# A change to a kernel

A Trainium2 kernel in Tile. Each change is traced through the code before it is run; then its result is given, and at the end why.

## The inputs

From the reference program:

~~~python
D_MODEL = 1024
BATCH = 1
SEQ = 512
DEPTH = 2
N_A_LAYERS = DEPTH // 2
N_B_LAYERS = DEPTH - N_A_LAYERS
HEAD_DIM = 64
RWKV_HEADS = D_MODEL // HEAD_DIM
DECAY_LORA = 64
AAA_LORA = 64
GATE_LORA = 160
ATTN_HEADS = D_MODEL // HEAD_DIM
KV_HEADS = 4
GROUP = ATTN_HEADS // KV_HEADS
WINDOW = 128
BLOCK = 128
D_FF = 2816
CONV_WIDTH = 3
RMS_EPS = 1e-6
GN_EPS = 64e-5
NEG_INF = -1e30
CHUNK = 64
Q_BLOCK = 128
N_BUCKETS = 32
MAX_DISTANCE = 128
A_HEADS = 4
A_HEAD_DIM = 64
A_V_DIM = 2 * A_HEAD_DIM
A_WIDTH = A_HEADS * A_V_DIM
B_HEADS = 8
B_HEAD_DIM = 64
B_WIDTH = B_HEADS * B_HEAD_DIM
IDX_HEADS = 8
IDX_DIM = 64
TOPK_MAX = 256
BIAS_HEADS = A_HEADS + B_HEADS
L0_WIDTH = A_WIDTH + B_WIDTH
L0_SIZES = (A_HEADS * 2 * A_HEAD_DIM, A_HEADS * 2 * A_HEAD_DIM, A_WIDTH,
            B_WIDTH, B_HEAD_DIM, B_HEAD_DIM,
            IDX_HEADS * IDX_DIM, IDX_DIM, IDX_HEADS,
            L0_WIDTH)
L0_COLS = sum(L0_SIZES)
C_HEADS = 16
C_NOPE = 64
C_ROPE = 32
C_V = 64
def setup_inputs(seed=0):
    out = dict(first_inputs(seed))
    for name, value in second_inputs(seed + 1).items():
        if name != "x":
            out[name + "_2"] = value
    return out
def setup_inputs(seed=0):
    import zlib
    import numpy as np
    out = dict(_drawn_inputs(seed))
    spreads = {}
    factors = {'w_decay1': 8.0,
     'w_decay2': 8.0,
     'sinks': 8.0,
     'conv_b': 3.357,
     'rel_bias_2': 3.871,
     'e_norm_2': 8.0,
     'e_lam_q1_2': 8.0,
     'e_lam_k1_2': 8.0,
     'e_lam_q2_2': 8.0,
     'e_lam_k2_2': 8.0,
     'e_subln_2': 8.0,
     'o_norm_2': 8.0,
     'o_q_norm_2': 8.0,
     'o_kv_norm_2': 8.0,
     'final_norm_2': 2.829}
    for name, (base, spread) in spreads.items():
        noise = np.random.default_rng([zlib.crc32(name.encode()), seed]).standard_normal(out[name].shape)
        drawn = base * np.exp(spread * noise) if base else spread * noise
        out[name] = __import__('jax').numpy.asarray(drawn.astype(out[name].dtype))
    for name, factor in factors.items():
        out[name] = (out[name] * factor).astype(out[name].dtype)
    return out
~~~

## The kernel

This version passes the check below. Parts that the changes do not touch are left out, as marked.

~~~python
import math
from contextlib import ExitStack, contextmanager
import numpy as np
import concourse.bass as bass
import concourse.tile as tile
from concourse import mybir
F32 = mybir.dt.float32
F32R = mybir.dt.float32r
AF = mybir.ActivationFunctionType
ALU = mybir.AluOpType
AX = mybir.AxisListType
PSUM = bass.MemoryType.PSUM
D = 1024
T = 512
VE = (1, 2)
KT = 8
TT = 4
# ... lines 18 to 25 left out
VEC_COLS = {}
def _vec_layout():
    at = 0
# ... lines 29 to 35 left out
    ):
        VEC_COLS[name] = (at, n)
        at += n
    return at
# ... lines 40 to 42 left out
def _ff_perm():
    idx = []
    for i in range(NF):
        idx.append(np.arange(i * 128, (i + 1) * 128))
        idx.append(FF + np.arange(i * 128, (i + 1) * 128))
# ... lines 48 to 60 left out
def _swa_perm():
    idx = []
    for gp in range(2):
        for hg in range(4):
            for e in range(2):
                head = (2 * gp + e) * 4 + hg
                idx.append(np.arange(head * 64, head * 64 + 64))
# ... lines 68 to 84 left out
def constants():
# ... lines 86 to 98 left out
    sel = np.zeros((40, 4, 128), np.float32)
    for j in range(4):
        sel[2 * j, j, :64] = 1
        sel[2 * j + 1, j, 64:] = 1
    sel[32:] = sel[:8]
    c["c_sel"] = sel.reshape(40, 512)
# ... lines 105 to 123 left out
def layout(inp):
    g = {k: np.asarray(v) for k, v in inp.items()}
# ... lines 126 to 141 left out
    for n, (at, w) in VEC_COLS.items():
        allv[:, at : at + w] = _cols(vec[n])
# ... lines 144 to 149 left out
    a["w_v"] = _tm(g["w_rkv"][0, 2], 512)
# ... lines 151 to 169 left out
    at = np.cumsum([0, 512, 512, 512, 512, 64, 64, 512, 64, 8, 1024])
    p = [w[:, at[i] : at[i + 1]] for i in range(10)]
# ... lines 172 to 196 left out
    return {k: np.ascontiguousarray(v) for k, v in a.items()}
def run(gen):
    for _ in gen:
        pass
def woven(*gens):
    live = list(gens)
# ... lines 203 to 211 left out
def interleave(*gens):
    run(woven(*gens))
def even(*gens):
    for _, _, g in sorted(((k + 0.5) / n, i, g) for i, (g, n) in enumerate(gens) for k in range(n)):
        next(g, None)
    for g, _ in gens:
        run(g)
def take(gen, n):
    for _ in range(n):
        try:
            v = next(gen)
        except StopIteration:
            return
        yield v
def chain(*gens):
    for g in gens:
        yield from g
HALF = slice(0, 64), slice(64, 128)
class Net:
# ... lines 231 to 250 left out
    def nm(self, s):
        self.n += 1
        return f"{s}_{self.n}"
    def pool(self, name, bufs=1, space=None):
        kw = {"space": space} if space is not None else {}
        return self.tc.tile_pool(name=name, bufs=bufs, **kw)
    def ps(self):
        return self.pp.tile([128, 512], F32, tag="ps", name=self.nm("ps"))
# ... lines 259 to 261 left out
    def vec(self, name, j=0, w=1):
        at = VEC_COLS[name][0] + j
        return self.vecs[:, at : at + w]
# ... lines 265 to 285 left out
    def wload(self, src, cols):
        held = self.loaded.pop((src.tensor.name, src.offset, cols), None)
        if held:
            return held
        raw = self.wp.tile([128, 1024], F32, tag="wr", name=self.nm("wr"))
        wp = self.wx if self.wat == 2 else self.wp
        self.wat = (self.wat + 1) % self.wbufs
        hi = wp.tile([128, 1024], F32R, tag="wh", name=self.nm("wh"))
        lo = wp.tile([128, 1024], F32R, tag="wl", name=self.nm("wl"))
# ... lines 295 to 304 left out
        ps = self.ps()
# ... lines 306 to 310 left out
    def dense_fm(self, src, xs, tok=slice(0, T), then=None, hook=None, early=None, begun=None):
        n = len(xs)
        ps, hi, lo, k = begun or (self.ps(), None, None, 0)
        at = 0
        while at < n:
            w = min(8, n - at) if n != 22 else min(8 if at == 0 else 7, n - at)
            if begun is None:
                hi, lo = self.wload(src[:, at * 128 : (at + w) * 128], w * 128)
            for j in range(k, w):
                c = slice(j * 128, j * 128 + 128)
                self.mm3(ps[:, tok], hi[:, c], lo[:, c], xs[at + j][0][:, tok], xs[at + j][1][:, tok], at + j == 0, at + j == n - 1)
                if hook:
                    hook()
                if early is not None and at + j == n - 6:
                    self.ahead(early, early.shape[1])
            at += w
        if then is not None and (then.tensor.name, then.offset, min(1024, then.shape[1])) not in self.loaded:
# ... lines 328 to 330 left out
    def dense_tm(self, src, xs, width, evac, tts=range(TT), load=None):
        n = len(xs)
        pss = {tt: self.ps() for tt in tts}
        step = 1024 // width
        for at in range(0, n, step):
            w = min(step, n - at)
            hi, lo = (load or self.wload)(src[:, at * width : (at + w) * width], w * width)
            for tt in tts:
                t = slice(tt * 128, tt * 128 + 128)
                for j in range(w):
                    c = slice(j * width, (j + 1) * width)
                    self.mm3(pss[tt][:, :width], xs[at + j][0][:, t], xs[at + j][1][:, t], hi[:, c], lo[:, c],
                             at + j == 0, at + j == n - 1)
                if at + w == n:
                    evac(tt, pss[tt])
                yield
    def dense_first(self, name, n=6):
# ... lines 348 to 350 left out
        pss = [self.ps() for _ in range(n)]
# ... lines 352 to 355 left out
        def part(w, j, tok):
            for m in range(n):
                c = slice(m * 128, m * 128 + 128)
                for i, (a, b) in enumerate(((0, 0), (0, 1), (1, 0))):
                    self.nc.tensor.matmul(pss[m][:, tok], w[a][:, c], xs[j][b][:, tok], start=j == 0 and i == 0 and tok.start == 0, stop=j == KT - 1 and i == 2,
                                          skip_group_check=True)
        ws = []
        for j in range(split):
            ws.append(self.wload(src[j], n * 128))
# ... lines 365 to 379 left out
        self.first = pss, rr, self.rstd_row(rr)
# ... lines 381 to 395 left out
    def rstd_a(self, acc, n, tts=range(TT)):
        nc = self.nc
        p4 = self.ps()
        for tt in tts:
            nc.tensor.matmul(p4[:, tt : tt + 1], acc[:, tt * 128 : tt * 128 + 128], self.ones[:, 0:1], start=True, stop=True)
        return self.rstd_b(p4, n, tts)
    def rstd_b(self, p4, n, tts=range(TT)):
        nc = self.nc
        a, b = tts[0], tts[-1] + 1
        rs = self.sp.tile([128, TT], F32, tag="rs", name=self.nm("rs"), bufs=2)
        nc.vector.tensor_scalar(out=rs[:, a:b], in0=p4[:, a:b], scalar1=1.0 / n, scalar2=EPS, op0=ALU.mult, op1=ALU.add)
        rr = self.sp.tile([128, TT], F32, tag="rr", name=self.nm("rr"), bufs=4)
        nc.gpsimd.tensor_tensor(out=rr[:, a:b], in0=rs[:, a:b], in1=self.mhalf[:, a:b], op=ALU.pow)
        return rr
    def rstd_row(self, rr, tts=range(TT)):
        row = self.ps()
        for tt in tts:
            self.nc.tensor.matmul(row[:, tt * 128 : tt * 128 + 128], rr[:, tt : tt + 1].to_broadcast([128, 128]), self.ident, start=True, stop=True)
# ... lines 414 to 441 left out
    def project(self, src, xs, gain, yg, nxt, whole, name):
        nc = self.nc
        acc = self.sp.tile([128, T], F32, tag="ssacc", name=self.nm("acc"), bufs=2)
        H = [slice(0, T // 2), slice(T // 2, T)]
# ... lines 446 to 448 left out
        for i, (m, tok) in enumerate(jobs):
# ... lines 450 to 469 left out
    def finish(self, f, yg, acc):
        nc = self.nc
        tok = slice(f * T // 2, (f + 1) * T // 2)
        tts = range(2 * f, 2 * f + 2)
        rr = self.rstd_a(acc, D, tts)
        yield
        row = self.rstd_row(rr, tts)
# ... lines 477 to 499 left out
    def run(self, upto=99):
        nc = self.nc
        with self.pool("const") as cp, self.pool("res") as self.rp, self.pool("xn") as self.xp, self.pool("ss") as self.sp, \
                self.pool("psum", bufs=8, space=PSUM) as self.pp, self.pool("dram", space=bass.MemoryType.DRAM) as self.dp, ExitStack() as es:
            self.cp = cp
            self.ident = cp.tile([128, 128], F32, name="ident")
            self.vecs = cp.tile([128, NVEC], F32, name="vecs")
            self.ones = cp.tile([128, 1], F32, name="ones")
            nc.vector.memset(self.ones, 1.0)
            self.mhalf = cp.tile([128, 64], F32, name="mhalf")
            nc.vector.memset(self.mhalf, -0.5)
            self.wp = es.enter_context(self.pool("w", bufs=2))
            self.wbufs, self.wat = 2, 0
            self.rwkv()
            self.wx = es.enter_context(self.pool("wx"))
            self.wbufs = 3
            self.dump("x1", self.x)
            if upto <= 1:
                return self.finish_x()
            self.ffn(0, "ng10")
            self.dump("x2", self.x)
            if upto <= 2:
                return self.finish_x()
            self.swa()
            self.dump("x3", self.x)
            if upto <= 3:
                return self.finish_x()
            self.ffn(1, "e_norm")
            self.dump("x4", self.x)
            if upto <= 4:
                return self.finish_x()
            self.diffdsa()
            self.dump("x5", self.x)
            if upto <= 5:
                return self.finish_x()
            self.mla()
    def finish_x(self):
        self.nc.sync.dma_start(out=self.out, in_=self.x)
    def rwkv(self):
        nc = self.nc
        with ExitStack() as es:
# ... lines 541 to 546 left out
            hv = kp.tile([128, 32], F32, name="hv")
            t12 = [kp.tile([128, T], F32R, tag=f"t12{i}", name=f"t12{i}") for i in range(3)]
            sel = self.sp.tile([40, 4, 128], F32R, tag="ssacc", name="sel", bufs=2)
            krT = [self.sp.tile([40, T], F32R, tag=tag, name=f"krT{hf}", bufs=bufs) for hf, (tag, bufs) in enumerate((("ssacc", 2), ("rowsb", 1)))]
            blk2 = kp.tile([128, 2], F32, name="blk2")
            nc.sync.dma_start(out=blk2, in_=self.i["c_blk2"])
            rblk = kp.tile([128, 8, 16], F32, name="rblk")
            nc.gpsimd.memset(rblk, 0.0)
            t3 = [kp.tile([128, T], F32R, name=f"t3{m}") for m in range(3)]
            rk = [kp.tile([128, 4, 2, 2, 256], F32, tag=f"rk{hf}", name=f"rk{hf}") for hf in range(2)]
            KB = [t[:].rearrange("p j a b c -> p j (a b c)").rearrange("p j (c x) -> p j c x", x=128) for t in rk]
# ... lines 558 to 560 left out
            with self.pool("rw_mix") as mp:
# ... lines 562 to 566 left out
                nc.vector.tensor_scalar(out=hv[:, :8], in0=self.vec("wd0", 0, 8), scalar1=0.5, scalar2=None, op0=ALU.mult)
                nc.vector.tensor_scalar(out=hv[:, 8:], in0=self.vec("wd0", 8, 24), scalar1=-0.5, scalar2=None, op0=ALU.mult)
                row = self.rstd_row(rr)
                for m in range(8):
                    nc.gpsimd.tensor_tensor(out=rblk[:, m, 2 * m : 2 * m + 2], in0=blk2, in1=self.vec("r_k", m).to_broadcast([128, 2]), op=ALU.mult)
# ... lines 572 to 581 left out
                pss = [self.ps() for _ in range(6)]
                for j in range(KT):
# ... lines 584 to 586 left out
                    R.append(mix(0, j))
                    hi, lo = self.wload(self.i["w_rg"][j], 768)
                    for m in range(6):
                        c = slice(m * 128, m * 128 + 128)
                        self.mm3(pss[m], hi[:, c], lo[:, c], R[j][0], R[j][1], j == 0, j == KT - 1)
                def keep_raw(n, m, ps):
                    nc.scalar.activation(rk[m // 4][:, m % 4, :, "rk".index(n)], ps[:].rearrange("p (a b) -> p a b", a=2), AF.Copy)
                Wd = []
                for m in range(KT):
                    keep_raw("r", m, pss[m] if m < 6 else self.dense_fm(self.i["w_r"][m - 6], R))
                    mix(2, m, A[m])
                    if m >= 3:
                        Wd.append(mix(1, m - 3))
                Wd += [mix(1, j) for j in range(5, KT)]
                ps = self.dense_fm(self.i["w_l1"][0], Wd)
                tmp = mp.tile([128, T], F32, tag="mt", name="t1", bufs=3)
                nc.scalar.activation(tmp, ps, AF.Tanh)
                nc.scalar.activation(t12[0], tmp, AF.Copy)
                nc.vector.tensor_tensor(out=t12[2][:64], in0=tmp[:64], in1=t12[0][:64].bitcast(F32), op=ALU.subtract)
                norms = self.rwkv_norms(mp, rk, sel, blk2, krT)
                Wa, Wg = [], []
                for m in range(KT):
                    keep_raw("k", m, self.dense_fm(self.i["w_k"][m], A))
                    Wa.append(mix(4, m))
                    if m >= 3:
                        Wg.append(mix(5, m - 3))
                    next(norms)
                ps = self.dense_fm(self.i["w_l1"][1], Wa)
                next(norms)
                Wg += [mix(5, j) for j in range(5, KT)]
                nc.scalar.activation(t12[1], ps, AF.Copy)
                nc.vector.tensor_tensor(out=t12[2][64:], in0=ps[64:], in1=t12[1][64:].bitcast(F32), op=ALU.subtract)
                for m in range(2):
                    ps = self.dense_fm(self.i["w_g1"][m], Wg)
                    if m == 0:
                        XV = self.xp.tile([128, KT, T], F32, tag="xh", name="XV")
                    for j in range(4 * m, 4 * m + 4):
                        mix(3, j, XV[:, j])
                    n = (128, 64)[m]
                    sg = mp.tile([128, T], F32, tag="mt", name="sg", bufs=3)
                    nc.scalar.activation(sg[:n], ps[:n], AF.Tanh, scale=0.5)
                    nc.vector.tensor_scalar(out=sg[:n], in0=sg[:n], scalar1=0.5, scalar2=0.5, op0=ALU.mult, op1=ALU.add)
                    if m == 0:
                        self.split(t3[0][:], t3[1][:], sg)
                    else:
                        nc.scalar.activation(t3[2][:64], sg[:64], AF.Copy)
                        nc.vector.tensor_tensor(out=t3[2][32:64], in0=sg[32:64], in1=t3[2][32:64].bitcast(F32), op=ALU.subtract)
                run(norms)
            up = es.enter_context(self.pool("rw_uv"))
            UV = [up.tile([128, 8, 512], F32, tag=f"uv{hf}", name=f"UV{hf}") for hf in range(2)]
            PRt = [[up.tile([128, 4, 2, 128], F32, tag=f"pr{hf}{tt}", name=f"PR{hf}{tt}") for tt in range(2)] for hf in range(2)]
            PRx = self.rp.tile([128, 2, 8, 2, 128], F32, tag="x", name="PRx")
            PR = [[PRt[hf][c // 2][:, :, c % 2] if c < 4 else PRx[:, c // 2 - 2, 4 * hf : 4 * hf + 4, c % 2] for c in range(8)] for hf in range(2)]
            DC = [up.tile([128, 4, 8], F32, name=f"DC{hf}") for hf in range(2)]
# ... lines 641 to 660 stand in the diff
            ARx = self.xp.tile([128, 2, 2, 2, 8, 64], F32, tag="xh", name="ARx")
            AR = [[ARt[hf][c // 2][:, c % 2] if c < 4 else ARx[:, c // 2 - 2, hf, c % 2] for c in range(8)] for hf in range(2)]
# ... lines 663 to 669 stand in the diff
                nc.sync.dma_start(out=gnp[hf], in_=self.i["gn"][:, hf * 512 : hf * 512 + 512].partition_broadcast(128))
            ypl = [[((up, f"pr{hf}{f}"), (ap, f"ar{hf}{f}")) for f in range(2)] for hf in range(2)]
            Z = [lambda hf=hf: kp.tile([128, 512], F32, tag=f"t12{hf}", name=self.nm("Z")) for hf in range(2)]
            y = [[None, None], [None, None]]
            scan = self.rwkv_scan(ap, Z, AB, AR, KB, PR, DC, UV, bon, gnp, t3, w2, ypl, y)
            run(take(scan, 12))
            with self.after(self.mark.values()):
                run(sol[1])
            run(take(scan, 4))
            w2 += [self.wload(self.i["w_g2"][hf], 1024) for hf in range(2)]
            while not next(scan):
                pass
            yg = kp.tile([128, KT, T], F32, tag="rk0", name="yg")
            W = kp.tile([128, 2, 2, 1024], F32R, tag="rk1", name="W")
            acc = self.sp.tile([128, T], F32, tag="ssacc", name="acc", bufs=2)
            def out(f):
                tok = slice(f * 256, f * 256 + 256)
                def load(m):
                    if f:
                        return self.wload(self.i["w_or"][m], 1024)
                    raw = self.wp.tile([128, 1024], F32, tag="wr", name=self.nm("wr"))
                    nc.sync.dma_start(out=raw, in_=self.i["w_or"][m])
                    self.split(W[:, m % 2, 0], W[:, m % 2, 1], raw[:])
                    return W[:, m % 2, 0], W[:, m % 2, 1]
                nxt = load(0)
                for m in range(KT):
                    ps = self.ps()[:, :256]
                    hi, lo = nxt
                    if m < KT - 1:
                        nxt = load(m + 1)
                    if f and m < 4:
                        for j in (2 * m, 2 * m + 1):
                            nc.sync.dma_start(out=self.x[:, j], in_=self.i["x"][:, j])
                    if f and m == 4:
                        self.pre_start("ng02")
                    if f and m >= 4:
                        for _ in range(2):
                            next(fin[0], None)
                    for j in range(KT):
                        c = slice(j * 128, j * 128 + 128)
                        yh, yl = y[j // 4][f]
                        self.mm3(ps, hi[:, c], lo[:, c], yh[:, j % 4], yl[:, j % 4], j == 0, j == KT - 1)
                        if j % 4 == 3:
                            yield
                    nc.scalar.activation(yg[:, m, tok], ps, AF.Copy, scale=self.vec("ng01", m))
                    if m == 0:
                        nc.scalar.activation(acc[:, tok], ps, AF.Square)
# ... lines 717 to 721 left out
            interleave((scan, 1), (out(0), 1))
            self.x = self.rp.tile([128, KT, T], F32, tag="x", name="x")
            run(out(1))
# ... lines 725 to 728 left out
    def rwkv_norms(self, mp, rk, sel, blk2, krT):
# ... lines 730 to 732 left out
        nc.scalar.activation(sel, raw, AF.Copy)
# ... lines 734 to 738 left out
        def sums(m, sq):
            for tt in range(TT):
                o = (m // 4 * 4 + tt) * 8 + 2 * (m % 4)
                nc.tensor.matmul(pn[:, o : o + 2], sq[:, tt // 2, tt % 2 * 128 : tt % 2 * 128 + 128], blk2, start=True, stop=True)
# ... lines 743 to 749 left out
        for m in range(8):
            sq = self.sp.tile([128, 2, 256], F32, tag="sssq", name=self.nm("sq"), bufs=2)
            nc.scalar.activation(sq, rk[m // 4][:, m % 4, :, 1], AF.Square, scale=self.vec("k_k", m))
# ... lines 753 to 761 left out
        for hf in range(2):
            pt = self.ps()
            for tt in range(TT):
                nc.tensor.transpose(pt[:40, tt * 128 : tt * 128 + 128], kr[:, hf * 4 + tt], self.ident)
            nc.scalar.activation(krT[hf], pt[:40], AF.Copy)
            nc.vector.tensor_tensor(out=krT[hf][32:40], in0=pt[32:40], in1=krT[hf][32:40].bitcast(F32), op=ALU.subtract)
        yield
    def rwkv_el(self, rk, KB, PRt, PRx, DC, bon, hv, t12, sel, rblk, krT):
# ... lines 770 to 772 left out
        with self.pool("rw_el") as ep:
# ... lines 774 to 776 left out
            for i in range(2):
                raw = self.wp.tile([128, 1024], F32, tag="wr", name=self.nm("l2"))
# ... lines 779 to 783 left out
                w2.append(w)
                yield
            pb = self.ps()
            items = [(m, f) for m in range(8) for f in range(2)]
            st = {}
            def tile(tag, bufs, w=W):
                return ep.tile([128, w], F32, tag=tag, name=self.nm(tag), bufs=bufs)
            def rates(i):
                m, f = items[i]
# ... lines 793 to 795 left out
                for q in range(2):
                    nc.tensor.matmul(ps[q][:, :W], w2[q][:, c], t12[q][:, tok], start=True, stop=False)
                    hi = slice(64 * q, 64 * q + 64)
                    nc.tensor.matmul(ps[q][:, :W], w2[q][hi, c], t12[2][hi, tok], start=False, stop=True)
                nc.tensor.matmul(ps[0][:, W:], sel[:, m % 4], krT[m // 4][:, tok], start=True, stop=True)
                t0, t1 = tile("th0", 2), tile("th1", 3)
                nc.scalar.activation(t0, ps[0][:, :W], AF.Tanh, bias=hv[:, m : m + 1], scale=0.5)
                nc.scalar.activation(t1, ps[1][:, :W], AF.Tanh, bias=hv[:, 8 + m : 9 + m], scale=-0.5)
                st[i] = dict(t0=t0, t1=t1, row=ps[0][:, W:], r=rk[m // 4][:, m % 4, f, 0], k=rk[m // 4][:, m % 4, f, 1])
            def decay(i):
                m, f = items[i]
# ... lines 807 to 814 left out
                nc.scalar.activation(d["t"], d["t1"], AF.Identity, scale=hv[:, 24 + m : 25 + m], bias=hv[:, 24 + m : 25 + m])
                E1 = d["E1"] = ep.tile([128, 4, 65], F32, tag="E1", name=self.nm("E1"), bufs=2)
# ... lines 817 to 820 left out
            def scaled(i):
                m, f = items[i]
# ... lines 823 to 827 left out
                if f:
                    parts = [(PRx[:, :, m], slice(0, 4))]
                else:
                    parts = [(PRt[m // 4][q][:, m % 4], slice(2 * q, 2 * q + 2)) for q in range(2)]
                for pr, cs in parts:
                    n = cs.stop - cs.start
                    dims = [list(x) for x in pr.ap[1:-2]]
                    at = lambda off, step: bass.AP(pr.tensor, pr.offset + off, [pr.ap[0]] + dims + [[step, 2], [1, 64]])
                    sh = (lambda a: a.rearrange("p (a b) t -> p a b t", b=2)) if n == 4 else (lambda a: a)
                    nc.gpsimd.tensor_tensor(out=at(0, 192), in0=sh(v3(d["r"])[:, cs]), in1=sh(E1[:, cs, 1:]), op=ALU.mult)
                    nc.gpsimd.tensor_tensor(out=at(64, 64), in0=sh(v3(d["kk"][:])[:, cs]), in1=sh(E1[:, cs, :64]), op=ALU.mult)
                d["rb"] = tile("rb", 2)
                nc.gpsimd.tensor_tensor(out=d["rb"], in0=d["r"], in1=k2, op=ALU.mult)
                nc.gpsimd.tensor_copy(DC[m // 4][:, m % 4, 4 * f : 4 * f + 4], E1[:, :, 64])
                kb = KB[m // 4][:, m % 4, 4 * f : 4 * f + 4]
# ... lines 843 to 848 left out
            def bonus(i):
                m, f = items[i]
                nc.tensor.matmul(pb[:16, f * W : f * W + W], rblk[:, m], st[i]["rb"], start=i == 0, stop=m == 7, skip_group_check=True)
            n = len(items)
# ... lines 853 to 866 left out
            for tt in range(TT):
                nc.tensor.transpose(pt[:, tt * 16 : tt * 16 + 16], pbs[:, tt * 128 : tt * 128 + 128], self.ident[:16, :16])
            for hf in range(2):
                nc.vector.tensor_copy(bon[hf], pt[:, : 16 * TT].rearrange("p (a b) -> p a b", a=TT)[:, :, 8 * hf : 8 * hf + 8])
    def rwkv_a(self, g, KB, PR, AB, AR, UV, rmask):
        nc = self.nc
        late = None
        def values(hf, ci, AK):
            pv = [self.ps(), self.ps()]
            for h in range(8):
                hc = slice(h * 64, h * 64 + 64)
                for par in range(2):
                    kr, zr = slice(64 * par, 64 * par + 64), slice(64 * (1 - par), 64 * (1 - par) + 64)
                    nc.tensor.matmul(pv[par][zr, hc], AK[kr, (h % 2) * 4 + h // 2], UV[hf][kr, 2 * ci + par, hc], start=True, stop=True)
            for par in range(2):
                zr = slice(64 * (1 - par), 64 * (1 - par) + 64)
                nc.scalar.activation(UV[hf][zr, 2 * ci + par], pv[par][zr], AF.Copy)
        AB.append(self.xp.tile([128, 2, 2, 8, 64], F32, tag=f"xl{g}", name=f"AB{g}"))
        for hf, ci in ((hf, ci) for ci in (2 * g, 2 * g + 1) for hf in range(2)):
            AK = self.sp.tile([128, 8, 64], F32, tag="ssacc", name=self.nm("AK"), bufs=2)
            for par in range(2):
                c = 2 * ci + par
                kr, zr = slice(64 * par, 64 * par + 64), slice(64 * (1 - par), 64 * (1 - par) + 64)
                rc, pc = kr, zr
                ps = [self.ps(), self.ps()]
                for j in range(4):
                    for e in range(2):
                        r = slice(64 * e, 64 * e + 64)
                        nc.tensor.matmul(ps[e][:, j * 128 : j * 128 + 128], KB[hf][r, j, c], PR[hf][c][r, j], start=True, stop=True)
                for e in range(2):
                    p3 = ps[e][:].rearrange("p (j t) -> p j t", j=4)
                    he = slice(4 * e, 4 * e + 4)
                    nc.scalar.activation(AB[g][zr, ci % 2, hf, he], p3[zr, :, pc], AF.Copy)
                    nc.vector.tensor_tensor(out=AK[kr, he], in0=p3[kr, :, pc], in1=rmask[kr, :64].unsqueeze(1).to_broadcast([64, 4, 64]), op=ALU.mult)
                    if g:
                        nc.scalar.activation(AR[hf][c][:, he], p3[:, :, rc], AF.Copy)
                    else:
                        nc.vector.tensor_tensor(out=AR[hf][c][:, he], in0=p3[:, :, rc], in1=rmask[:, 64:].unsqueeze(1).to_broadcast([128, 4, 64]), op=ALU.mult)
                if g:
                    nc.gpsimd.tensor_tensor(out=AR[hf][c], in0=AR[hf][c], in1=rmask[:, 64:].unsqueeze(1).to_broadcast([128, 8, 64]), op=ALU.mult)
                yield
            if late:
                values(*late)
            late = hf, ci, AK
            yield
        values(*late)
        yield
    def rwkv_t(self, KB, chunks):
        for c in chunks:
            for t in KB:
                pk = self.ps()
                for j in range(4):
                    self.nc.tensor.transpose(pk[:, j * 128 : j * 128 + 128], t[:, j, c], self.ident)
                self.nc.scalar.activation(t[:, :, c], pk[:].rearrange("p (j x) -> p j x", j=4), AF.Copy)
                yield
    def rwkv_solve(self, AB, g, eng):
        nc = self.nc
        AB = AB[g]
        nc.gpsimd.memset(AB[32:64, :, :, :, :32], 0.0)
        nc.gpsimd.memset(AB[96:, :, :, :, :32], 0.0)
        tags = ("wr", "wr") if eng is nc.vector else ("wh", "wl")
        M = self.wp.tile([128, 32, 32], F32, tag=tags[0], name=self.nm("M"))
        X = self.wp.tile([128, 32, 32], F32, tag=tags[1], name=self.nm("X"))
        if eng is nc.vector:
            tmp = self.sp.tile([128, T], F32, tag="rowsb", name=self.nm("tmp"))
        else:
            tmp = self.wp.tile([128, T], F32, tag="wl", name=self.nm("tmp"))
        Af = AB.rearrange("p c f h t -> p (c f h) t")
# ... lines 935 to 947 left out
        X1 = self.wp.tile([128, 32, 32], F32, tag="wr", name=self.nm("X1"))
# ... lines 949 to 955 left out
        G = self.wp.tile([128, 32, 32], F32, tag="wr", name=self.nm("G"))
        for g in range(2):
            gs = slice(16 * g, 16 * g + 16)
            ps = [self.ps(), self.ps()]
            for p in range(16):
                for i, r0 in enumerate((0, 64)):
# ... lines 962 to 964 left out
            for i, r0 in enumerate((0, 64)):
# ... lines 966 to 968 left out
        for g in range(2):
            gs = slice(16 * g, 16 * g + 16)
            ps = [self.ps(), self.ps()]
            for p in range(16):
                for i, r0 in enumerate((0, 64)):
# ... lines 974 to 976 left out
            for i, r0 in enumerate((0, 64)):
# ... lines 978 to 980 left out
    def rwkv_scan(self, ap, Zf, AB, AR, KBt, PR, DC, UV, bon, gnp, t3, w2, ypl, y):
# ... lines 982 to 989 left out
        def state_in(hf, c):
            kr, zr = rows(c)
            p = pz[hf, c] = self.ps()
            for j in range(4):
                nc.tensor.matmul(p[:, j * 128 : j * 128 + 128], PR[hf][c][:, j], S[hf][:, j], start=j == 0, stop=True, skip_group_check=True)
            Z[hf, c] = Zf[hf]()
            self.mark["v"] = nc.vector.tensor_tensor(out=Z[hf, c][zr], in0=p[zr], in1=UV[hf][zr, c], op=ALU.add)
        def solved(hf, c):
# ... lines 998 to 1000 left out
            z = Z[hf, c][zr] if c else UV[hf][zr, c]
            for h in range(8):
                mm = nc.tensor.matmul(pz[hf, c][zr, hsl[h]], AB[c // 4][zr, c // 2 % 2, hf, hA[h]], z[:, hsl[h]], start=True, stop=True, skip_group_check=True)
            self.mark["t"], self.mark["s"] = mm, nc.scalar.activation(UV[hf][zr, c], pz[hf, c][zr], AF.Copy)
        def state_out(hf, c):
# ... lines 1006 to 1010 left out
            for j in range(4):
                for e in range(2):
                    r = slice(64 * e, 64 * e + 64)
                    nc.tensor.matmul(p[r, j * 64 : j * 64 + 64], KBt[hf][:, j, c, r], UV[hf][:, c, hsl[2 * j + e]], start=c == 0, stop=True,
                                     skip_group_check=True)
            for e in range(2):
                r = slice(64 * e, 64 * e + 64)
                nc.vector.tensor_tensor(out=S[hf][r, :, r], in0=p[r, :256].rearrange("p (j i) -> p j i", j=4),
                                        in1=DC[hf][r, :, c : c + 1].to_broadcast([64, 4, 64]), op=ALU.mult)
        def output(hf, c):
            kr, zr = rows(c)
            for h in range(8):
                nc.tensor.matmul(pz[hf, c][kr, hsl[h]], AR[hf][c][:, hA[h]], UV[hf][:, c, hsl[h]], start=c == 0, stop=True, skip_group_check=True)
# ... lines 1024 to 1026 left out
            if c % 2:
                posts.append((hf, self.rwkv_post(hf, c // 2, ap, ysb[hf], UV[hf], bon[hf], gnp[hf], t3, w2, y, ypl[hf])))
# ... lines 1029 to 1067 left out
    def rwkv_post(self, hf, tt, ap, yc, UV, bon, gnp, t3, w2, y, ypl):
        nc = self.nc
        tok = slice(tt * 128, tt * 128 + 128)
# ... lines 1071 to 1084 left out
        for par in range(2):
            r = slice(64 * par, 64 * par + 64)
            nc.gpsimd.tensor_tensor(out=bv[r], in0=UV[r, 2 * tt + par].rearrange("p (h i) -> p h i", h=8),
                                    in1=bon[r, tt].unsqueeze(2).to_broadcast([64, 8, 64]), op=ALU.mult)
# ... lines 1089 to 1107 left out
        f = tt // 2
        if tt % 2 == 0:
            y[hf][f] = [pool.tile([128, 4, 256], F32R, tag=tag, name=self.nm("y")) for pool, tag in ypl[f]]
        tk = slice(tt % 2 * 128, tt % 2 * 128 + 128)
# ... lines 1112 to 1116 left out
    def ffn(self, l, nxt):
        nc = self.nc
        with self.pool("ff_hid") as hp:
            hid = self.hilo(hp, NF, "hid")
            with self.pool("ff_up") as up:
                pss, _, row = self.first
                row = self.row_sb(row)
                for i in range(NF):
                    au = []
                    for s in range(2):
                        m = 2 * i + s
                        ps = pss[m] if m < 6 else self.dense_fm(self.i["w_up"][l, m - 6], self.xs, then=self.i["w_up"][l, m - 5] if m < 2 * NF - 1 else self.i["w_down"][l, 0])
# ... lines 1129 to 1135 left out
                        au.append(t)
# ... lines 1137 to 1141 left out
    def swa(self):
        nc = self.nc
        ident = self.ident
        with self.pool("sw_a") as ap, ExitStack() as es:
# ... lines 1146 to 1148 left out
            V = ap.tile([128, TT, 256], F32, name="V")
# ... lines 1150 to 1189 left out
            def values(it):
                gp, blk = it
                k0 = 0 if blk else 1
                S = SS.pop(it)
                PT = {}
                for e in range(2):
                    for kc in range(k0, 2):
                        pt = self.ps()
                        for hg in range(4):
                            o = (kc - k0) * 128
                            nc.tensor.transpose(pt[:, hg * 128 : hg * 128 + 128], S[:, e, hg, o : o + 128], ident)
                        PT[e, kc] = op.tile([128, 512], F32, tag="PT", name=self.nm("PT"), bufs=6)
                        nc.scalar.activation(PT[e, kc], pt, AF.Copy)
                        yield
                po = self.ps()
                for kc in range(k0, 2):
                    for e in range(2):
                        g = 2 * gp + e
                        nc.tensor.matmul(po[64 * e : 64 * e + 64], V[:, blk - 1 + kc, g * 64 : g * 64 + 64], PT[e, kc], start=kc == k0, stop=kc == 1)
                    yield
                q = slice(blk * 128, blk * 128 + 128)
                oh, ol = out[gp]
                self.split(oh[:, :, q], ol[:, :, q], po[:].rearrange("p (h q) -> p h q", h=4))
                yield
# ... lines 1214 to 1229 left out
            items = [(gp, blk) for gp in range(2) for blk in range(TT)]
            with self.pool("sw_p") as pp:
                pss, rr, row = self.first
# ... lines 1233 to 1236 left out
                for m in range(2):
# ... lines 1238 to 1241 left out
                    for i in range(3 * m, 3 * m + 3):
                        query(i, pss[i], pp)
                even((self.dense_tm(self.i["w_kv"][0], xk, 256,
                                    lambda tt, ps: nc.scalar.activation(V[:, tt], ps[:, :256], AF.Copy, scale=rr[:, tt : tt + 1])), 8), (scores(items[0]), 9))
# ... lines 1246 to 1248 left out
            begun = chain(*(self.begin(self.i["w_oa"], [(out[0][0][:, j], out[0][1][:, j]) for j in range(4)], m, 4) for m in range(2)))
            for i in range(1, 9):
                live = [(values(items[i - 1]), 7)]
                if i < 8:
                    live.append((scores(items[i]), 9))
                if i < 4:
                    live.append((take(q67, 6), 6))
                if i == 4:
                    run(q67)
                    oh, ol = self.out_hilo()
                    out[1] = oh[:, :4], ol[0]
                if i > 4:
                    live.append((take(begun, 2), 2))
                even(*live)
            run(begun)
# ... lines 1264 to 1267 left out
    def submin(self, out, ps, mask, mn, first=3e38):
# ... lines 1269 to 1284 left out
    def bias_tile(self, h, pool, tag, bufs=1):
# ... lines 1286 to 1299 left out
    def diffdsa(self):
        nc = self.nc
        with self.pool("e_keep") as kp, ExitStack() as es:
# ... lines 1303 to 1306 left out
            va = kp.tile([128, TT, 512], F32, name="va")
            vb = kp.tile([128, TT, 128], F32, name="vb")
            gate = kp.tile([128, KT, T], F32, name="gate")
            sel = [None] + [kp.tile([128, 128 * (q + 1)], F32, name=f"sel{q}") for q in (1, 2, 3)]
# ... lines 1311 to 1315 left out
            with self.pool("e_p") as pp:
# ... lines 1317 to 1334 left out
                def index():
                    pt = self.ps()
                    for tt in range(TT):
                        t = slice(tt * 128, tt * 128 + 128)
                        nc.tensor.transpose(pt[:, t], vt[:, t], self.ident)
                    nc.scalar.activation(vb, pt[:].rearrange("p (a b) -> p a b", a=TT), AF.Copy)
# ... lines 1341 to 1346 left out
                    for qb in (3, 2, 1):
                        w = 128 * (qb + 1)
                        sc = sel[qb]
# ... lines 1350 to 1363 left out
                    for qb in (3, 2, 1):
                        yield from self.topk(sel[qb], sel[qb], qb)
# ... lines 1366 to 1377 left out
                run(side)
                oh, ol = None, None
                parts = self.diff_parts(ap, qa, ka, va, lam, subln, gate) + self.dsa_parts(ap, qb_, kb, vb, sel, gate)
                even((self.dense_tm(self.i["w_eva"][0], xn, 512,
                                    lambda tt, ps: nc.scalar.activation(va[:, tt], ps, AF.Copy, scale=rr[:, tt : tt + 1])), 16), parts[0][0])
            self.oh, self.ol = oh, ol = self.out_hilo()
            for i in range(len(parts)):
                live = [parts[i][1]]
                if i + 1 < len(parts):
                    live.append(parts[i + 1][0])
                if i and parts[i - 1][2]:
                    live.append(parts[i - 1][2])
# ... lines 1390 to 1393 left out
    def diff_parts(self, ap, qa, ka, va, lam, subln, gate):
        nc = self.nc
        ident = self.ident
        at = [128 * qb * (qb + 1) // 2 for qb in range(5)]
        SS, ST, PO = {}, {}, {}
        def scores(h):
# ... lines 1400 to 1402 left out
            def combine(qb):
                c = slice(at[qb], at[qb + 1])
# ... lines 1405 to 1408 left out
            for qb in range(TT):
                w = 128 * (qb + 1)
                q = slice(qb * 128, qb * 128 + 128)
                c = slice(at[qb], at[qb + 1])
# ... lines 1413 to 1424 left out
        def values(h):
            S, st = SS.pop(h), ST[h]
            po = PO[h] = self.ps()
            def turn(qb):
                pt = self.ps()
                for kc in range(qb + 1):
                    o = at[qb] + kc * 128
                    nc.tensor.transpose(pt[:, kc * 128 : kc * 128 + 128], S[:, 0, o : o + 128], ident)
                PT = self.wp.tile([128, T], F32, tag="wl", name=self.nm("PT"))
                nc.scalar.activation(PT[:, : 128 * (qb + 1)], pt[:, : 128 * (qb + 1)], AF.Copy)
                return PT
            PT = turn(0)
            yield
            for qb in range(TT):
                nxt = turn(qb + 1) if qb < 3 else None
                yield
                q = slice(qb * 128, qb * 128 + 128)
                for kc in range(qb + 1):
                    nc.tensor.matmul(po[:, q], PT[:, kc * 128 : kc * 128 + 128], va[:, kc, h * 128 : h * 128 + 128], start=kc == 0, stop=kc == qb,
                                     skip_group_check=True)
                sq = self.sp.tile([128, T], F32, tag="sssq", name=self.nm("sq"), bufs=2)
                nc.scalar.activation(sq[:, :128], po[:, q], AF.Square, scale=st[:, 2, 2 * qb : 2 * qb + 1], accum_out=st[:, 0, qb : qb + 1])
                PT = nxt
                yield
        def end(h):
# ... lines 1450 to 1458 left out
            for qb in range(TT):
# ... lines 1460 to 1464 left out
        return [((scores(h), 9), (values(h), 9), (end(h), 3)) for h in range(4)]
    def dsa_parts(self, ap, qb_, kb, vb, sel, gate):
# ... lines 1467 to 1469 left out
        def scores(n, qb):
# ... lines 1471 to 1477 left out
            def bias(i):
# ... lines 1479 to 1481 left out
                t = self.wp.tile([128, T], F32, tag="wr", name=self.nm("b2"))
                nc.gpsimd.tensor_tensor(out=t[:, :w], in0=bt, in1=sel[qb], op=ALU.add)
# ... lines 1484 to 1501 left out
        def values(qb):
            q = slice(qb * 128, qb * 128 + 128)
            S = SS.pop(qb)
            PT = {}
            def turn(kc):
                PT[kc] = self.wp.tile([128, 2, T], F32, tag="wl", name=self.nm("PT"))
                for e in range(2):
                    pt = self.ps()
                    for j in range(4):
                        nc.tensor.transpose(pt[:, j * 128 : j * 128 + 128], S[:, 4 * e + j, kc * 128 : kc * 128 + 128], ident)
                    nc.scalar.activation(PT[kc][:, e], pt, AF.Copy)
                    yield
            yield from turn(0)
            po = self.ps()
            for kc in range(qb + 1):
                if kc < qb:
                    yield from turn(kc + 1)
                for e in range(2):
                    nc.tensor.matmul(po[64 * e : 64 * e + 64], vb[:, kc, 8:72], PT[kc][:, e], start=kc == 0, stop=kc == qb)
                yield
            y = self.sp.tile([128, 4, 128], F32, tag="ssacc", name=self.nm("y"), bufs=2)
            nc.vector.tensor_tensor(out=y, in0=po[:].rearrange("p (h q) -> p h q", h=4), in1=gate[:, 4:, q], op=ALU.mult)
            self.split(self.oh[:, 4:, q], self.ol[1][:, :, q], y[:])
            yield
        return [((scores(n, qb), 9), (values(qb), 3 * qb + 4), None) for n, qb in enumerate((3, 2, 1, 0))]
    def mla(self):
        nc = self.nc
        ident = self.ident
        with self.pool("m_keep") as kp:
            gate = kp.tile([128, KT, T], F32, name="gate")
            V = kp.tile([128, TT, D], F32, name="V")
# ... lines 1533 to 1539 left out
            with self.pool("m_p") as pp:
# ... lines 1541 to 1546 left out
                pss, rr, row = self.first
# ... lines 1548 to 1551 left out
                def latent():
                    nc.vector.tensor_tensor(out=ktab, in0=ktab, in1=row, op=ALU.mult)
                    nc.vector.tensor_tensor(out=t, in0=pss[5], in1=ktab, op=ALU.mult)
                    for m in (0, 1, 2, 3, 4):
                        nc.vector.tensor_tensor(out=lat[:, m], in0=pss[m], in1=row, op=ALU.mult)
# ... lines 1557 to 1604 left out
                values = [self.dense_tm(self.i["w_ukv"][n], kl, 512,
                                        lambda tt, ps, n=n: nc.scalar.activation(V[:, tt, n * 512 : n * 512 + 512], ps, AF.Copy, scale=rrk[:, tt : tt + 1]))
                          for n in range(2)]
                even((chain(*values), 8), (chain(query(0), query(1)), 10))
            oh, ol = self.out_hilo()
            with self.pool("m_a") as ap:
                SS = {}
                at = [128 * qb * (qb + 1) // 2 for qb in range(5)]
                def scores(h):
                    qh, kh = qk.pop(h)
                    S = SS[h] = ap.tile([128, at[4]], F32, tag="S", name=self.nm("S"), bufs=4)
                    st = ap.tile([128, 3, 4], F32, tag="st", name=self.nm("st"), bufs=4)
                    def scale(qb):
                        c = slice(at[qb], at[qb + 1])
                        nc.vector.reciprocal(st[:, 2, qb : qb + 1], st[:, 1, qb : qb + 1])
                        nc.vector.tensor_scalar(out=S[:, c], in0=S[:, c], scalar1=st[:, 2, qb : qb + 1], scalar2=None, op0=ALU.mult)
                    for qb in range(TT):
                        w = 128 * (qb + 1)
                        c = slice(at[qb], at[qb + 1])
# ... lines 1624 to 1632 left out
                def values(j):
                    PT = {}
                    def turn(kc):
                        for e in range(2):
                            pt = self.ps()
                            c = slice(kc * 128, T)
                            for qb in range(kc, TT):
                                o = at[qb] + kc * 128
                                nc.tensor.transpose(pt[:, qb * 128 : qb * 128 + 128], SS[2 * j + e][:, o : o + 128], ident)
                            PT[kc, e] = ap.tile([128, T], F32, tag="PT", name=self.nm("PT"), bufs=5)
                            nc.scalar.activation(PT[kc, e][:, c], pt[:, c], AF.Copy)
                            yield
                    yield from turn(0)
                    po = self.ps()
                    for kc in range(TT):
                        if kc < 3:
                            yield from turn(kc + 1)
                        c = slice(kc * 128, T)
                        for e in range(2):
                            h = 2 * j + e
                            nc.tensor.matmul(po[64 * e : 64 * e + 64, c], V[:, kc, h * 64 : h * 64 + 64], PT[kc, e][:, c], start=kc == 0, stop=kc == 3,
                                             skip_group_check=True)
                        yield
                    y = ap.tile([128, T], F32, tag="y", name=self.nm("y"), bufs=2)
                    nc.vector.tensor_tensor(out=y, in0=po, in1=gate[:, j], op=ALU.mult)
                    self.split(oh[:, j], ol[j // 4][:, j % 4], y[:])
                    yield
                for p in range(9):
                    live = []
                    if p + 1 < 8:
                        live.append((chain(query(2 * p + 2), query(2 * p + 3)), 10))
                    if 0 <= p < 8:
                        live.append((chain(scores(2 * p), scores(2 * p + 1)), 10))
                    if 0 <= p - 1:
                        live.append((values(p - 1), 13))
                    even(*live)
            self.final([(oh[:, j], ol[j // 4][:, j % 4]) for j in range(KT)])
    def final(self, xs):
        nc = self.nc
        acc = self.sp.tile([128, T], F32, tag="ssacc", name=self.nm("acc"), bufs=2)
        H = [slice(0, T // 2), slice(T // 2, T)]
        jobs = [(m, slice(0, T)) for m in range(4)] + [(m, H[f]) for f in range(2) for m in range(4, KT)]
        with self.pool("fin") as fp:
            def end(f):
                tok, tts = H[f], range(2 * f, 2 * f + 2)
                rr = self.rstd_a(acc, D, tts)
                yield
                row = self.rstd_row(rr, tts)
# ... lines 1681 to 1687 left out
            for i, (m, tok) in enumerate(jobs):
# ... lines 1689 to 1692 left out
            run(fin[0])
            run(fin[1])
def emit(tc, ins, out, dbg=None, upto=99):
    Net(tc, ins, out, dbg).run(upto)
def kernel(**inputs):
# ... lines 1698 to 1701 left out
    ins = {n: nc.dram_tensor("in_" + n, a.shape, mybir.dt.from_np(a.dtype), kind="ExternalInput").ap() for n, a in arrays.items()}
# ... lines 1703 to 1705 left out
    r = run_bass_kernel_spmd(nc, [{"in_" + n: a for n, a in arrays.items()}], core_ids=[0])
    y = np.asarray(r.results[0]["out_y"])
    return np.ascontiguousarray(y.transpose(1, 0, 2).reshape(D, T).T)[None]
~~~

## The check

Each version is built for the chip and then run in the instruction-level simulator with its race detector on. The run must end, and the outputs must be finite and agree with the reference within bounds. A version can fail by a data race, a semaphore race, a deadlock, NaN or inf, wrong values, a read of memory that it has not written, or a refusal by the build. The simulator fills memory that was never written with NaN and refuses most reads of bytes that still belong to an earlier tile. Tile gives a tile its slot at its first write; tiles of one tag take their slots in the order in which the code first writes them, while other ready work may be reordered; a deadlock over slots is found when the kernel is built.

## Change 1, to the kernel above

~~~diff
--- before.py
+++ after.py
@@ -641,20 +641,24 @@
             bon = [up.tile([128, TT, 8], F32, name=f"bon{hf}") for hf in range(2)]
             rmask = up.tile([128, 128], F32, name="rmask")
             nc.sync.dma_start(out=rmask, in_=self.i["c_rmask"])
-            def values(hf, tts, tags):
-                pss = {tt: self.ps() for tt in tts}
-                for at in range(0, KT, 2):
-                    w = self.wp.tile([128, 1024], F32, tag=tags[at // 2 % len(tags)], name=self.nm("wv"))
-                    nc.sync.dma_start(out=w, in_=self.i["w_v"][hf, :, at * 512 : at * 512 + 1024])
-                    for tt, ps in pss.items():
+            wv = {}
+            def values(hf, tts):
+                if hf not in wv:
+                    wv[hf] = []
+                    for q, tag in enumerate((("wr", "wr", "wh", "wl"), ("wh", "wl", "wh", "wl"))[hf]):
+                        wv[hf].append(self.wp.tile([128, 1024], F32, tag=tag, name=self.nm("wv")))
+                        nc.sync.dma_start(out=wv[hf][q], in_=self.i["w_v"][hf, :, q * 1024 : q * 1024 + 1024])
+                for tt in tts:
+                    ps = self.ps()
+                    for q in range(4):
                         for j in range(2):
-                            nc.tensor.matmul(ps, XV[:, at + j, tt * 128 : tt * 128 + 128], w[:, j * 512 : j * 512 + 512], start=at + j == 0, stop=at + j == KT - 1)
-                        if at + 2 == KT:
+                            nc.tensor.matmul(ps, XV[:, 2 * q + j, tt * 128 : tt * 128 + 128], wv[hf][q][:, j * 512 : j * 512 + 512],
+                                             start=q + j == 0, stop=q == 3 and j == 1)
+                        if q == 3:
                             nc.scalar.activation(UV[hf][:64, 2 * tt], ps[:64], AF.Copy)
                             nc.scalar.activation(UV[hf][64:, 2 * tt + 1], ps[64:], AF.Copy)
                         yield
-            early = chain(values(0, range(TT), ("wr", "wh", "wl")), values(1, range(2), ("wr", "wh", "wl")))
-            interleave((early, VE[0]), (self.rwkv_el(rk, KB, PRt, PRx, DC, bon, hv, t12, sel, rblk, krT), VE[1]))
+            interleave((chain(values(0, range(TT)), values(1, range(2))), VE[0]), (self.rwkv_el(rk, KB, PRt, PRx, DC, bon, hv, t12, sel, rblk, krT), VE[1]))
             AB = []
             ap = es.enter_context(self.pool("rw_scan"))
             ARt = [[ap.tile([128, 2, 8, 64], F32, tag=f"ar{hf}{tt}", name=f"AR{hf}{tt}") for tt in range(2)] for hf in range(2)]
@@ -663,7 +667,7 @@
             gnp = [ap.tile([128, 2, 512], F32, tag=f"gnp{hf}", name=f"gnp{hf}") for hf in range(2)]
             run(self.rwkv_a(0, KB, PR, AB, AR, UV, rmask))
             sol = [self.rwkv_solve(AB, g, (nc.vector, nc.gpsimd)[g]) for g in range(2)]
-            interleave((chain(values(1, range(2, 4), ("wh", "wl")), self.rwkv_a(1, KB, PR, AB, AR, UV, rmask), self.rwkv_t(KB, range(7))), 1), (sol[0], 2))
+            interleave((chain(values(1, range(2, 4)), self.rwkv_a(1, KB, PR, AB, AR, UV, rmask), self.rwkv_t(KB, range(7))), 1), (sol[0], 2))
             run(take(sol[1], 35))
             w2 = []
             for hf in range(2):
~~~

### Trace

1. The diff, hunk by hunk.
 - Hunk 1a: `values(hf, tts, tags)` becomes `values(hf, tts)` with a dictionary `wv`. Four `[128, 1024]` F32 tiles per `hf` are made on its first call, with tags `wr, wr, wh, wl` for hf 0 and `wh, wl, wh, wl` for hf 1, in pool `w`.
 - Hunk 1b: the loops are swapped. `tt` is outer with one `ps` tile each, and the weight quarter `q` is inner.
 - Hunk 1c: flags become `start=q + j == 0` and `stop=q == 3 and j == 1`. The UV copies sit under `q == 3`.
 - Hunk 1d: `early` is inlined into the `interleave` call with `rwkv_el`.
 - Hunk 2: the later call drops its tags and reuses `wv[1]`.

2. Indices and flags. For q=0 the DMA reads columns 0:1024, and for q=3 columns 3072:4096, which is 8 blocks of 512. The matmul pairs `XV[:, 2 * q + j]` with `wv[hf][q][:, j * 512 : ...]`. At q=0, j=0 that is block 0; at q=2, j=1 it is XV block 5 with columns 2560:3072; at q=3, j=1 it is block 7. Before, `at` was 2q, so the pairing is identical. `q + j == 0` holds only at (0,0), and the stop holds only at (3,1). Each group has its own `ps` tile and 8 matmuls of 512 fp32 columns, one bank. The sums are the old ones.

3. Operands. Both matmul operands are F32 in SBUF and the output is PSUM. The copies read PSUM on ScalarE and write F32 SBUF. Nothing here is illegal. The weight bytes are written by `dma_start(out=wv[hf][q], ...)` before any matmul in code order. `wv[1]` is filled when `values(1, range(2))` starts, so the later call finds `hf in wv` and reads the same tiles. `UV` rows: `tt` writes `2 * tt` on partitions 0-63 and `2 * tt + 1` on 64-127, unchanged.

4. Lifetimes in pool `w`. `self.wp` is opened with `bufs=2`, so each of `wr`, `wh`, `wl` has two slots. Before, a weight tile was read by all of its `tt` in one sweep of the inner loop and then was free. For hf 0, tile `at=0` was dead after 4 steps, `at=2` after 8. Now `wv[0][0]` is read at tt=0, q=0 (step 1), tt=1 (step 5), tt=2 (step 9) and tt=3 (step 13). `wv[0][1]` is last read at step 14. Both sit in `wr`, so from step 1 to step 13 both `wr` slots are taken.

5. Does anything else need `wr` in that span? In `rwkv_el`: `raw = self.wp.tile([128, 1024], F32, tag="wr", name=self.nm("l2"))`, once for each `i in range(2)`, ending each trip with `w2.append(w)` and `yield`. The fill of `raw` and the making of `w` are in omitted lines. The names and the later read `w2[q][:, c]` show that `w` is the second LoRA weight derived from `raw`.
 In the interleave the `values` chain is listed first with 1 and `rwkv_el` second with 2. The body of `woven` is omitted; its list order puts step 1 of `values` before the first `raw`. Step 1 creates and fills all four hf 0 tiles. So the `wr` order is `wv[0][0]`, `wv[0][1]`, raw0, raw1. raw0 cannot be written before `wv[0][0]` is released, which is after the matmul of step 13.

6. Is that only a delay? If step 13 can run without `rwkv_el`, the wait ends. Trips by hand:
 - Round 1: values step 1 (tt=0, q=0, first write of ps(tt0)); el makes raw0 and raw1.
 - Round 2: values step 2; el passes `pb = self.ps()` and moves on to its items.
 - Round 5: values step 5, first write of ps(tt1).
 - Round 13: values step 13, first write of ps(tt3). By then `rwkv_el` has had 24 resumptions, 22 of them beyond the raw loop.
 `rates(0)` starts with `nc.tensor.matmul(ps[q][:, :W], w2[q][:, c], t12[q][:, tok], start=True, stop=False)`. The allocation of that `ps` is omitted, but it is a PSUM tile, and the pool `psum` is drawn from elsewhere through `self.ps()`, all of tag `ps`. So its first write stands in code order near round 2, before ps(tt3) at round 13.

7. Following the chain. Tiles of one tag are first written in code order. Therefore:
 - ps(tt3) may be first written only after the `ps` of `rates(0)`.
 - the `ps` of `rates(0)` is first written by a matmul that reads `w2[0]`.
 - `w2[0]` comes from raw0, which needs a `wr` slot.
 - that slot is freed only after the tt=3, q=0 matmul reads `wv[0][0]`.
 - that matmul is itself the first write of ps(tt3).
 This is a closed cycle. Reordering of other ready work does not open it, since the tag order is what binds. Even free PSUM slots do not help: eight exist, but the order holds the turn.

8. Would the old code have met the same cycle? There, `pss = {tt: self.ps() for tt in tts}` had all four tiles first written in steps 1 to 4. The first `wr` tile was read only in those steps. The `ps` of `rates(0)` may stand between ps(tt0) and ps(tt3), but the old tags `wr, wh, wl` took only one `wr` slot at step 1. raw0 took the second slot at once, so `w2[0]` was available. The second `wr` tile makes the difference here.

9. The remaining places. hf 1 takes both slots of `wh` and `wl` and holds them until `values(1, range(2, 4))` ends. In that span `rwkv_solve` with `nc.vector` uses `("wr", "wr")`, `rowsb` and later `wr`, so no conflict is visible. `sol[1]` uses `wh`/`wl` but starts at `run(take(sol[1], 35))`, after the interleave, so it closes. `ARx` on tag `xh` waits for the last XV reads, which come before `rwkv_a(1, ...)` in the chain and need nothing from it. Whether `w` in `rwkv_el` lives in `wh` or `wl` is omitted.

10. Weighing. The arithmetic, operands and data sources hold. The first fault is the wait cycle between raw0's `wr` slot and the PSUM tile of tt=3. It is independent of timing, given that `values` goes first and `rates(0)` is issued before round 13; the hidden bodies of `woven` and of the item loop are the remaining doubt. The forecast is a slot deadlock reported when the kernel is built.

Verdict before the run: it deadlocks (chance of passing: 10 in 100).

### Result

The version deadlocked.

~~~text
DeadlockException: Deadlock detected!
Tile l2_219_1194 (needed by I-1195, InstDMACopy from kernel.py::783) is waiting for a slot of tag 'wr' of pool 'w' (bufs=2); all of that tag's slots are held by wv_214_1178, wv_215_1180.
Tile wv_396_1752 (needed by I-1753, InstDMACopy from kernel.py::650) is waiting for a slot of tag 'wh' of pool 'w' (bufs=2); all of that tag's slots are held by wv_216_1182, wv_394_1748.
Tile wv_397_1754 (needed by I-1755, InstDMACopy from kernel.py::650) is waiting for a slot of tag 'wl' of pool 'w' (bufs=2); all of that tag's slots are held by wv_217_1184, wv_395_1750.
Tile E1_255_1304 (needed by I-1305, InstMemset from kernel.py::821) is waiting for a slot of tag 'E1' of pool 'rw_el' (bufs=2); all of that tag's slots are held by E1_233_1238, E1_242_1265.
If the tiles on a line above must be live at the same time, raise bufs= for their tag or give some of them another tag.
  line 1708, in kernel: with tile.TileContext(nc) as tc:
~~~

## Trying a fix

Steps 4 to 7 found this fault: l2_219 is raw0, and wv_214 and wv_215 are the hf 0 quarters filling `wr`. The wv_396, wv_397 and E1_255 lines follow from the same stall. Hf 0 must leave raw0 one `wr` slot; spare `wh` slots can carry a quarter.

~~~diff
--- before.py
+++ after.py
@@ -646,5 +646,5 @@
                 if hf not in wv:
                     wv[hf] = []
-                    for q, tag in enumerate((("wr", "wr", "wh", "wl"), ("wh", "wl", "wh", "wl"))[hf]):
+                    for q, tag in enumerate((("wr", "wh", "wl", "wh"), ("wh", "wl", "wh", "wl"))[hf]):
                         wv[hf].append(self.wp.tile([128, 1024], F32, tag=tag, name=self.nm("wv")))
                         nc.sync.dma_start(out=wv[hf][q], in_=self.i["w_v"][hf, :, q * 1024 : q * 1024 + 1024])
~~~

One `wr` slot now stays free for raw0 and then raw1. Hf 0 fills both `wh` slots, but hf 1 asks for them only after the last hf 0 matmul. The LoRA weights likely lie outside `wh` and `wl`: wv_394 and wv_395 already held slots there while raw0 waited. No space is added and the sums are unchanged; left-out lines of `rwkv_el` are the remaining risk. Chance of passing: 90 in 100.

The patched version passed the check.

The run confirms that one `wr` quarter fewer cures the fault; the patched version was not run on a chip. The "must" goes beyond this run: a `raw` under another tag might also do. "asks for them only after the last hf 0 matmul" holds in code order only: `wv_394` already held `wh` beside `wv_216`. Given up is that early load, since hf 0 now fills `wh`.

## Why change 1 failed

The rule is the one stated under the check: a slot comes at the first write, in code order within a tag. So when all slots of a tag are held, at least one must be released by work that does not wait behind the tag's next tile. Before the change one `wr` slot was open to `raw`, and all four hf 0 sums were first written in the first four steps. The `ps` leg is likely, since the message names no PSUM tile.

On a chip. The build stops while the instructions are being ordered, so no program exists and nothing reaches a chip.

The trace in hindsight. The forecast was right. Steps 4 to 7 decided it and hold, with the `ps` leg likely. The message settles that `values` goes first, since `wv_214` to `wv_217` precede `l2_219`, and that `wr` is the blocked tag. The ring is likely closed earlier than the trace shows: if `rates(0)` is issued near round 2, the first write of the tt=1 `ps` at step 5 already stands behind it. Steps 5 to 8 rested on left-out lines: the bodies of `woven` and of the item loop, the fill of `raw`, and the `ps` allocation in `rates`. Step 9 left open whether `w` lives in `wh` or `wl`. The message speaks against both: a `w` still waiting on `raw` would stand before `wv_394` and `wv_395` in the tags' order. The patched version, with both `wh` slots held by hf 0, passed, which agrees.

To carry over. When a change creates several tiles of one tag up front and holds them across a whole outer loop, list who else first-writes that tag in the woven generator, and check whether releasing the held tiles depends on that generator, by its data or through the first-write order of another tag, such as that of the PSUM tiles. The danger is there when no slot of the tag is left for that generator.
